# A change to a kernel

A Trainium2 kernel in Tile. Each change is traced through the code before it is run; then its result is given, and at the end why.

## The inputs

From the reference program:

~~~python
D_MODEL = 1024
BATCH = 1
SEQ = 512
DEPTH = 2
EPS = 1e-6
SSD_HEAD_DIM = 64
SSD_INNER = D_MODEL
SSD_HEADS = SSD_INNER // SSD_HEAD_DIM
SSD_GROUPS = 2
SSD_STATE = 128
SSD_CONV = 4
SSD_CHUNK = 128
SSD_XBC = SSD_INNER + 2 * SSD_GROUPS * SSD_STATE
MLA_HEADS = D_MODEL // 128
MLA_NOPE = 128
MLA_ROPE = 64
MLA_V = 128
MLA_Q_LORA = D_MODEL // 2
MLA_KV_LORA = D_MODEL // 4
MLA_QBLOCK = 128
ROPE_THETA = 10000.0
GDN_HEAD_K = 128
GDN_HEAD_V = 128
GDN_V_HEADS = D_MODEL // GDN_HEAD_V
GDN_QK_HEADS = GDN_V_HEADS // 2
GDN_CONV = 4
GDN_CHUNK = 64
GDN_QK = GDN_QK_HEADS * GDN_HEAD_K
GDN_VW = GDN_V_HEADS * GDN_HEAD_V
GDN_QKV = 2 * GDN_QK + GDN_VW
N_BRANCH = 3
D_FF = 4 * D_MODEL
IN_SIZES = (SSD_INNER, SSD_XBC, SSD_HEADS, MLA_Q_LORA, MLA_KV_LORA, MLA_ROPE,
            GDN_QKV, GDN_VW, GDN_V_HEADS, GDN_V_HEADS, N_BRANCH * D_MODEL)
kernel_name = 'hybrid_ssd_mla_gdn_parallel_block'
~~~

The reference program's inputs, by name, type and shape:

~~~text
x: float32 [1, 512, 1024]
positions: int32 [1, 512]
norm1_g: float32 [2, 1024]
w_in: float32 [2, 1024, 9568]
ssd_conv_w: float32 [2, 4, 1536]
ssd_conv_b: float32 [2, 1536]
ssd_dt_bias: float32 [2, 16]
ssd_a_log: float32 [2, 16]
ssd_d: float32 [2, 16]
ssd_norm_g: float32 [2, 1024]
mla_q_norm_g: float32 [2, 512]
mla_w_uq: float32 [2, 512, 1536]
mla_kv_norm_g: float32 [2, 256]
mla_w_ukv: float32 [2, 256, 2048]
gdn_conv_w: float32 [2, 4, 2048]
gdn_dt_bias: float32 [2, 8]
gdn_a_log: float32 [2, 8]
gdn_norm_g: float32 [2, 128]
w_ssd_out: float32 [2, 1024, 1024]
w_mla_out: float32 [2, 1024, 1024]
w_gdn_out: float32 [2, 1024, 1024]
w_out: float32 [2, 1024, 1024]
norm2_g: float32 [2, 1024]
w_up: float32 [2, 1024, 4096]
w_down: float32 [2, 4096, 1024]
final_norm_g: float32 [1024]
~~~

## The kernel

This version passes the check below. Parts that the changes do not touch are left out, as marked.

~~~python
import itertools
from contextlib import ExitStack, contextmanager
import numpy as np
import concourse.bass as bass
import concourse.tile as tile
from concourse import mybir
from concourse._compat import with_exitstack
F32 = mybir.dt.float32
F32R = mybir.dt.float32r
BF16 = mybir.dt.bfloat16
I32 = mybir.dt.int32
AF = mybir.ActivationFunctionType
ALU = mybir.AluOpType
AX = mybir.AxisListType
PSUM = bass.MemoryType.PSUM
DRAM = bass.MemoryType.DRAM
P = 128
S = 512
T = S // P
D = 1024
KD = D // P
EPS = 1e-6
O_SZ, O_XBC, O_DT, O_CQ, O_CKV, O_KR = 0, 1024, 2560, 2576, 3088, 3344
O_GQ, O_GK, O_GV, O_GZ, O_GB, O_GA, O_GATE = 3408, 3920, 4432, 5456, 6480, 6488, 6496
NBLK = 6
HALVES = (slice(0, S // 2), slice(S // 2, S))
PARAMS = ('gdn_conv_w', 'ssd_conv_w', 'ssd_conv_b', 'norm1_g', 'ssd_norm_g', 'mla_q_norm_g', 'mla_kv_norm_g',
          'gdn_norm_g', 'norm2_g')
ROWS = ('ssd_dt_bias', 'gdn_dt_bias', 'ssd_a_log', 'gdn_a_log', 'ssd_d')
# ... lines 30 to 44 left out
    inv = 10000.0 ** (-(np.arange(0, 64, 2).astype(np.float64)) / 64.0)
# ... lines 46 to 50 left out
def hybrid_kernel(ctx, tc, a, out, depth=2, taps=None):
# ... lines 52 to 54 left out
    def mk(pl, shape, dt, tag, bufs=None):
        return pl.tile(shape, dt, tag=tag, name=f"{tag}_{next(uid)}", bufs=bufs)
    def tap(name, ap):
        if taps and name in taps:
            sync.dma_start(taps[name], ap)
    def f32(ap):
        return ap.bitcast(F32)
    def bc_mid(ap, n):
        sh = list(ap.shape)
        return ap.unsqueeze(1).to_broadcast([sh[0], n] + sh[1:])
    def bc_last(ap, n):
        sh = list(ap.shape)
        return ap.unsqueeze(len(sh)).to_broadcast(sh + [n])
    cst = ctx.enter_context(tc.tile_pool(name="cst", bufs=1))
    sp = ctx.enter_context(tc.tile_pool(name="sp", bufs=1))
    wp = ctx.enter_context(tc.tile_pool(name="wp", bufs=4))
    lp = ctx.enter_context(tc.tile_pool(name="lp", bufs=1))
    ps_acc = ctx.enter_context(tc.tile_pool(name="ps_acc", bufs=4, space=PSUM))
    ps_sm = ctx.enter_context(tc.tile_pool(name="ps_sm", bufs=3, space=PSUM))
    dr = ctx.enter_context(tc.tile_pool(name="dr", bufs=1, space=DRAM))
    def acc_bank():
        return mk(ps_acc, [P, 512], F32, "acc")
    def y_bank():
        return mk(ps_sm, [P, 512], F32, "yt", 1)
    def sm_bank():
        return mk(ps_sm, [P, 512], F32, "sm")
    cm = a["cmats"]
    ct = mk(cst, [P, NBLK * P + 80], F32, "ct")
    def blk(i):
        return ct[:, i * P : (i + 1) * P]
# ... lines 85 to 95 left out
    def load_constants():
        sync.dma_start(ct[:, P : NBLK * P], cm[:, P : NBLK * P])
        sync.dma_start(inv_c, cm[:, (NBLK + 2) * P : (NBLK + 2) * P + 2])
        dve.tensor_copy(id_b, ident)
# ... lines 100 to 125 left out
    def split_half(raw, hold=None):
        n = raw.shape[1]
        hi, lo = hold or (mk(wp, [P, n], F32R, "whi"), mk(wp, [P, n], F32R, "wlo"))
        with tc.high_priority():
            act.copy(hi, raw)
            dve.tensor_tensor(lo, raw, f32(hi), ALU.subtract)
        return hi, lo
    def weights(w2d, c0, n, K, hold=None):
        kt = min(1024 // n, K // P)
        step = 512 // n
        for k0 in range(0, K // P, kt):
            raw = mk(wp, [P, kt * n], F32, "wraw", 2)
            sync.dma_start(raw.rearrange("p (k n) -> p k n", n=n),
                           w2d[k0 * P : (k0 + kt) * P, c0 : c0 + n].rearrange("(k p) n -> p k n", p=P))
            for q in range(0, kt, step):
                hi, lo = split_half(raw[:, q * n : (q + step) * n], hold and hold[k0 + q])
                v = lambda x: x.rearrange("p (k n) -> p k n", n=n)
                yield k0 + q, v(hi), v(lo)
    def mm3(o, ah, al, bh, bl, start, stop, more=False):
        pe.matmul(o, ah, bh, start=start, stop=False, skip_group_check=more)
        pe.matmul(o, ah, bl, start=False, stop=False, skip_group_check=more)
        pe.matmul(o, al, bh, start=False, stop=stop, skip_group_check=more)
    def dense_F(gen, cols, K, xh, xl, mid=None, banks=None):
        pss = banks or [acc_bank() for _ in cols]
        last = K // P - 1
        if mid:
            gen = list(gen)
            for i, hf in enumerate(HALVES):
                for ps, c in zip(pss, cols):
                    for k0, wh, wl in gen:
                        for k in range(wh.shape[1]):
                            kk = k0 + k
                            mm3(ps[:, hf], wh[:, k, c], wl[:, k, c], xh[kk][:, hf], xl[kk][:, hf], kk == 0, kk == last)
                if i == 0:
                    mid()
            return pss
        for k0, wh, wl in gen:
            for ps, c in zip(pss, cols):
                for k in range(wh.shape[1]):
                    a_, b_ = wh[:, k, c], wl[:, k, c]
                    mm3(ps[: a_.shape[1], :], a_, b_, xh[k0 + k], xl[k0 + k], k0 + k == 0, k0 + k == last)
        return pss
    def tiles(n):
        return [slice(i, i + P) for i in range(0, n, P)]
    def dense_T(gen, n, K, xh, xl, evac, cols=lambda w: w, mid=None, hook=None):
        pss = [acc_bank()[:, :n] for _ in range(T)]
        last = K // P - 1
        def part(w, ts):
            k0, wh, wl = w
            for t in ts:
                tok = slice(t * P, (t + 1) * P)
                for k in range(wh.shape[1]):
                    kk = k0 + k
                    mm3(pss[t], xh[kk][:, tok], xl[kk][:, tok], cols(wh[:, k, :]), cols(wl[:, k, :]), kk == 0, kk == last)
        if hook:
            gen = list(gen)
            for t in range(T):
                for w in gen:
                    part(w, (t,))
                evac(t, pss[t])
                hook(t)
            return
        if mid:
            lead = [next(gen) for _ in range(4)]
            for w in lead:
                part(w, (0, 1))
            mid()
            for w in lead:
                part(w, (2, 3))
        for w in gen:
            part(w, range(T))
        for t in range(T):
            evac(t, pss[t])
    def split_act(hi, lo, src):
        with tc.high_priority(30):
            act.copy(hi, src)
            dve.tensor_tensor(lo, src, f32(hi), ALU.subtract)
    def split_gain(hi, lo, ps, g):
        act.activation(hi, ps, AF.Copy, scale=g)
        dve.scalar_tensor_tensor(lo, ps, g, f32(hi), ALU.mult, ALU.subtract)
    def rsq(o, ss, scale, eps, exp=None):
        dve.tensor_scalar(o, ss, scale, eps, ALU.mult, ALU.add)
        pool.tensor_tensor(o, o, (exp if exp is not None else nhalf)[:, : o.shape[1]], ALU.pow)
    def silu2(o, x):
        act.activation(o, x, AF.Tanh, scale=0.5)
        dve.scalar_tensor_tensor(o, o, 1.0, x, ALU.add, ALU.mult)
    def hilo_tags(pl, base, n=KD, w=S):
        return ([mk(pl, [P, w], F32R, f"{base}h{k}") for k in range(n)],
                [mk(pl, [P, w], F32R, f"{base}l{k}") for k in range(n)])
    def square(o, x, pl, tag, bufs=2):
        jk = mk(pl, [P, 512], F32, tag, bufs)
        act.activation(jk, x, AF.Square, accum_out=o)
    def row_scale(ss):
        rs = mk(sp, [P, 1], F32, "nrs", 4)
        dve.tensor_tensor(rs, ss[:, 0:1], ss[:, 1:2], ALU.add)
        rsq(rs, rs, 1.0 / D, EPS)
        return rs
    def norm_half(i, xs, ssq, gcol, pl, hs, ls, tag="xr", bufs=4):
        xr = []
        for t in (2 * i, 2 * i + 1):
# ... lines 226 to 235 left out
    def load_params(ly):
        pc = mk(sp, [P, 155], F32, "pc", 2)
        prow = mk(sp, [P, 64], F32, "prow", 2)
        if ly == 0:
            act.dma_start(pc, a["pcols"][ly])
        else:
            sync.dma_start(pc, a["pcols"][ly])
            sync.dma_start(prow, a["prows"][ly].partition_broadcast(P))
        return pc, prow
    h_pool = ExitStack()
    hpl = h_pool.enter_context(tc.tile_pool(name="hp", bufs=1, reuse_waits="tile"))
# ... lines 247 to 249 left out
    def in_order(start):
        last = {}
        for i in nc.cur_bb.bb.instructions[start:]:
            if i.engine in last:
                tc.add_manual_dep(i, last[i.engine], mybir.DependencyInfo(mybir.DependencyClass.NoSync, mybir.DependencyReason.DATA),
                                  reason="in_order")
            last[i.engine] = i.name
        return [next(i for i in reversed(nc.cur_bb.bb.instructions) if i.engine == e.engine) for e in (act, dve)]
# ... lines 258 to 262 left out
    def spin(n):
        for i in range(n):
            pe.matmul(ps_warm, warm[:, :P], warm, start=True, stop=True)
# ... lines 266 to 273 left out
    def load_x(t):
        for i in range(2):
            hf = slice(i * 512, (i + 1) * 512)
            sync.dma_start(xt[:, t, hf], xsrc[t * P : (t + 1) * P, hf])
    def load_w(i):
        sync.dma_start(raws[i].rearrange("p (k n) -> p k n", n=512),
                       a["w_in"][0][2 * i * P : (2 * i + 2) * P, O_CQ : O_CQ + 512].rearrange("(k p) n -> p k n", p=P))
    def squares(t):
        for i in range(2):
            square(ssq[t][:, i : i + 1], xt[:, t, i * 512 : (i + 1) * 512], hpl, "hj")
        rs[t] = row_scale(ssq[t])
    def scale(t):
        xr[t] = mk(hpl, [P, D], F32, "xr", 4)
        dve.tensor_scalar(xr[t], xt[:, t], rs[t], None, ALU.mult)
    def split_w(*ks):
        for k in ks:
            hi, lo = split_half(raws[k // 2][:, k % 2 * 512 : k % 2 * 512 + 512], hold[k])
            first[k] = hi, lo
    def turn(g):
        banks = [sm_bank() for _ in range(3)] + [y_bank()]
        tok = HALVES[g]
        for b in range(4):
            for q in range(2):
                for j in range(2):
                    c = q * 256 + j * P
                    pe.transpose(banks[b][:, c : c + P], xr[2 * g + j][:, (b + 4 * q) * P : (b + 4 * q + 1) * P], ident)
        def put(*ks):
            for k in ks:
                split_gain(xh[k][:, tok], xl[k][:, tok], banks[k % 4][:, k // 4 * 256 : k // 4 * 256 + 256], params[0][:, 124 + k : 125 + k])
        piece[g] = put
    def products(ts, *ks):
        for k in ks:
            for t in ts:
                tok = slice(t * P, (t + 1) * P)
                mm3(cq_ps[t], xh[k][:, tok], xl[k][:, tok], *first[k], k == 0, k == KD - 1)
# ... lines 309 to 346 left out
    for ly in range(depth):
# ... lines 348 to 354 left out
        def behind():
            with ExitStack() as es:
                for i in ends if ly == 0 else ():
                    es.enter_context(tc.issue_after(i))
                yield
# ... lines 360 to 368 left out
            def second_half():
                norm_half(1, [xt[:, t] for t in range(T)], ssq, lambda k: col(g_n1 + k), xpl, xh, xl)
# ... lines 371 to 373 left out
        ml = mp.enter_context(tc.tile_pool(name="ml", bufs=1, reuse_waits="tile"))
# ... lines 375 to 423 left out
        def cum_rows(pl):
# ... lines 425 to 436 left out
            W = mk(pl, [P, T, P], F32R, "cw")
            M = mk(pl, [P, T, 4, P], F32R, "cm")
# ... lines 439 to 448 left out
        def seg_exp(pl, o, t, h0):
            w = mk(pl, [P, P], F32R, "sg", 2)
            dve.tensor_scalar(w, f32(cum[0][:, t]), sel[:, h0 // 4 : h0 // 4 + 1], None, ALU.mult)
            ps = sm_bank()
            pe.matmul(ps, w, cum[1][:, t].rearrange("p i l -> p (i l)"), start=True, stop=True)
            of = o.rearrange("p i l -> p (i l)")
            act.activation(of, ps, AF.Relu, scale=-1.0)
            act.activation(of, of, AF.Exp, scale=-1.0)
        mixed = [None] * KD
        def out_proj(w2d, br, yh, yl, pl, part=range(4)):
            for dp in part:
                tg = []
                for ps in dense_F(weights(w_in, O_GATE + br * D + dp * 256, 256, D), tiles(256), D, xh, xl):
                    t_ = mk(pl, [P, S], F32, "cva", 2)
                    act.activation(t_, ps, AF.Tanh, scale=0.5)
                    tg.append(t_)
                for j, ps in enumerate(dense_F(weights(w2d, dp * 256, 256, D), tiles(256), D, yh, yl)):
                    d = 2 * dp + j
                    if mixed[d] is None:
                        mixed[d] = mk(lp, [P, S], F32, "mix", 8)
                        dve.scalar_tensor_tensor(mixed[d], tg[j], 1.0, ps, ALU.add, ALU.mult)
                    else:
                        dve.scalar_tensor_tensor(tg[j], tg[j], 1.0, ps, ALU.add, ALU.mult)
                        dve.tensor_tensor(mixed[d], mixed[d], tg[j], ALU.add)
# ... lines 473 to 491 left out
        def ck_out(t, ps):
            act.copy(ck_tok[t], ps[:, :256])
            dve.tensor_copy(kr[:, t], bc_mid(ps[:, 256:320], 2))
            dve.tensor_copy(sv[:, t], ps[:, 320:352])
# ... lines 496 to 499 left out
        def rope(src):
            sw_ = mk(lp, [P, S], F32, "mix", 8)
            for i in range(4):
                act.dma_start(sw_[32 * i : 32 * i + 32], src[32 * (i ^ 1) : 32 * (i ^ 1) + 32])
            ta = mk(lp, [P, S], F32, "mix", 8)
            dve.tensor_tensor(ta, src, cosT, ALU.mult)
            dve.tensor_tensor(sw_, sw_, sinT, ALU.mult)
            dve.tensor_tensor(ta, ta, sw_, ALU.add)
            return ta
        kd = mk(lp, [P, S], F32, "mix", 8)
        ps = sm_bank()
        for t in range(T):
            pe.transpose(ps[:, t * P : (t + 1) * P], kr[:, t].rearrange("p i n -> p (i n)"), ident)
        act.copy(kd, ps)
        kpe = rope(kd)
        kph = mk(ml, [P, S], F32R, "kph")
        kps = mk(ml, [P, S], F32R, "kps")
        act.copy(kph, kpe)
        act.copy(kps[:64], kpe[:64])
        dve.tensor_tensor(kps[64:], kpe[64:], f32(kph[64:]), ALU.subtract)
        pts = [mk(ml, [P, S], F32R, f"pt{i}") for i in range(2)]
# ... lines 521 to 525 left out
        scale = (128 + 64) ** -0.5
        yh, yl = hilo_tags(lp, "y")
        for hp in range(4):
            def q_weights():
                for k0 in (0, 2):
# ... lines 531 to 533 left out
                    for k in range(2):
# ... lines 535 to 538 left out
                        pv = lambda x: x[:, 256:].rearrange("p (h n) -> p h n", h=2)
                        act.copy(nv(hi), rv[:, :, :P])
                        act.copy(pv(hi), rv[:, :, P:])
                        dve.tensor_tensor(nv(lo), rv[:, :, :P], f32(nv(hi)), ALU.subtract)
                        dve.tensor_tensor(pv(lo), rv[:, :, P:], f32(pv(hi)), ALU.subtract)
                        yield k0 + k, hi.unsqueeze(1), lo.unsqueeze(1)
            *pq, pp = dense_F(q_weights(), tiles(384), 512, cqh, cql)
            def head_tiles(pss, nm, c=None):
                res = []
                for ps in pss:
                    hi = mk(ml, [P, S], F32R, nm + "h", 3)
                    lo = mk(ml, [P, S], F32R, nm + "l", 3)
                    if c is None:
                        split_act(hi, lo, ps)
                    else:
                        act.mul(hi, ps, c)
                        dve.scalar_tensor_tensor(lo, ps, c, f32(hi), ALU.mult, ALU.subtract)
                    res.append((hi, lo))
                return res
            qs = head_tiles(pq, "q", scale)
            qp = mk(ml, [P, S], F32, "qp")
            act.mul(qp, pp, scale)
# ... lines 561 to 565 left out
            for j in range(2):
                half, other = (slice(64 * i, 64 * i + 64) for i in (j, 1 - j))
                act.copy(qps[j][half], qr[half])
                dve.tensor_tensor(qpl[j][half], qr[half], f32(qps[j][half]), ALU.subtract)
                act.copy(qps[j][other], qd[other])
            wkv = list(weights(a["mla_w_ukv"][ly], hp * 512, 512, 256))
            with tc.high_priority(30):
                ks = head_tiles(dense_F(wkv, [slice(0, P), slice(256, 256 + P)], 256, ckh, ckl), "k")
            vs = [[mk(ml, [P, T, P], F32R, nm, 2) for nm in ("vh", "vl")] for _ in range(2)]
            def ev(t, ps):
                for j in range(2):
                    split_act(*(x[:, t, :] for x in vs[j]), ps[:, j * P : (j + 1) * P])
            dense_T(wkv, 256, 256, ckh, ckl, ev, lambda w: w.rearrange("p (h n) -> p h n", h=2)[:, :, P:])
            for j in range(2):
                qh, ql = qs[j]
                kh, kl = ks[j]
                pn = []
                for t in range(T):
# ... lines 584 to 586 left out
                    o = ps[:, :n]
                    pe.matmul(o, qh[:, tok], kh[:, :n], start=True, stop=False)
                    pe.matmul(o, qh[:, tok], kl[:, :n], start=False, stop=False)
                    pe.matmul(o, ql[:, tok], kh[:, :n], start=False, stop=False)
                    pe.matmul(o, qps[j][:, tok], kps[:, :n], start=False, stop=False)
                    pe.matmul(o, qpl[j][:, tok], kph[:, :n], start=False, stop=False)
                    pe.matmul(ps[:, t * P : n], id_b, am_b[:, : n - t * P], start=False, stop=True)
                    n = (t + 1) * P
                    o = ps[:, :n]
                    mx = mk(sp, [P, 1], F32, "mx", 8)
                    dve.tensor_reduce(mx, o, AX.X, ALU.max, negate=True)
                    pt_ = mk(ml, [P, (t + 1) * P], F32, f"pn{t}", 2)
                    sm = mk(sp, [P, 1], F32, "sme", 8)
                    act.activation(pt_[:, :n], o, AF.Exp, bias=mx, accum_out=sm)
                    dve.reciprocal(sm, sm)
                    dve.tensor_scalar(pt_[:, :n], pt_[:, :n], sm, None, ALU.mult)
                    pn.append(pt_)
                po = y_bank()
                for kbs in ((0,), (1,), (3, 2)):
# ... lines 606 to 611 left out
                    if len(kbs) == 1:
# ... lines 613 to 615 left out
                        parts = [(kbs[0], kbs[0] * P, 0)]
                    else:
                        th, tl = pts
                        split_act(th[:, P:], tl[:, P:], ps[:, :n])
                        parts = [(2, 2 * P, 2 * P), (3, 2 * P, 0)]
                    for kb, c0, c in parts:
                        v_h, v_l = (x[:, kb, :] for x in vs[j])
                        o = po[:, c0:]
                        w = S - c0
                        pe.matmul(o, v_h, th[:, c : c + w], start=kb == 0, stop=False)
                        pe.matmul(o, v_h, tl[:, c : c + w], start=False, stop=False)
                        pe.matmul(o, v_l, th[:, c : c + w], start=False, stop=kb == T - 1)
                split_act(yh[2 * hp + j], yl[2 * hp + j], po)
                tap(f"oT{2 * hp + j}", f32(yh[2 * hp + j]))
            if hp == 0:
                dec, ndec, beta, dtq, dsk, g24 = step_sizes()
        mp.close()
        y_mla = (yh, yl)
        def conv_silu(pl, ps, taps_, bias, o):
            acc = mk(pl, [P, S], F32, "cva", 2)
            with tc.high_priority():
                if bias is None:
                    act.activation(acc, ps, AF.Copy, scale=taps_[3])
                else:
                    act.activation(acc, ps, AF.Identity, scale=taps_[3], bias=bias)
                for d in (1, 2, 3):
                    dve.scalar_tensor_tensor(acc[:, d:], ps[:, : S - d], taps_[3 - d], acc[:, d:], ALU.mult, ALU.add)
                silu2(o, acc)
        def silu_T(pl, c0, o):
            dense_T(weights(w_in, c0, 512, D), 512, D, xh, xl, lambda t, ps: silu2(o[:, t, :], ps))
        bp = ExitStack()
        br = bp.enter_context(tc.tile_pool(name="br", bufs=1, reuse_waits="tile"))
        def ssd_group(g, yh, yl):
            h0 = 8 * g
            xs = mk(br, [P, T, 512], F32, "tok", 5)
            z = mk(br, [P, T, 512], F32, "tok", 5)
            bt = mk(br, [P, S], F32, "ft", 6)
            ctl = mk(br, [P, S], F32, "ft", 6)
            btok = mk(br, [P, T, P], F32, "kt", 2)
            def conv(ps, c, o):
                conv_silu(br, ps, [sconv(j, c) for j in range(4)], col(sconv_b + c), o)
            for which, c in ((bt, 8 + g), (ctl, 10 + g)):
                (ps,) = dense_F(weights(w_in, O_XBC + c * P, P, D), tiles(P), D, xh, xl)
                conv(ps, c, which)
            ps = sm_bank()
            for t in range(T):
                pe.transpose(ps[:, t * P : (t + 1) * P], bt[:, t * P : (t + 1) * P], ident)
            act.activation(btok.rearrange("p t n -> p (t n)"), ps, AF.Copy, scale=0.25)
            for cp in range(2):
                for j, pj in enumerate(dense_F(weights(w_in, O_XBC + 512 * g + 256 * cp, 256, D), tiles(256), D, xh, xl)):
                    xf = mk(br, [P, S], F32, "ft4", 2)
                    conv(pj, 4 * g + 2 * cp + j, xf)
                    ps = sm_bank()
                    for t in range(T):
                        pe.transpose(ps[:, t * P : (t + 1) * P], xf[:, t * P : (t + 1) * P], ident)
                    act.copy(xs[:, :, (2 * cp + j) * P : (2 * cp + j + 1) * P], ps.rearrange("p (t n) -> p t n", t=T))
            silu_T(br, O_SZ + 512 * g, z)
            hv8 = lambda x: x.rearrange("p (h n) -> p h n", h=8)
            ss = mk(sp, [P, T], F32, "sss")
            st = None
            for t in range(T):
                tok = slice(t * P, (t + 1) * P)
                e2 = [mk(br, [P, 4, P], F32, "eE", 2) for _ in range(2)]
                for q in range(2):
                    seg_exp(br, e2[q], t, h0 + 4 * q)
                ps = sm_bank()
                pe.matmul(ps[:, :P], bt[:, tok], ctl[:, tok], start=True, stop=True)
                cb = mk(br, [P, P], F32, "gk", 2)
                dve.scalar_tensor_tensor(cb, ps[:, :P], 0.25, incl, ALU.mult, ALU.mult)
                for e in e2:
                    dve.tensor_tensor(e, e, bc_mid(cb, 4), ALU.mult)
                xd = mk(br, [P, 512], F32, "wk0")
                dve.tensor_tensor(hv8(xd), hv8(xs[:, t, :]), bc_last(dtq[:, t, h0 : h0 + 8], 64), ALU.mult)
                py = sm_bank()
                for h in range(8):
                    pe.matmul(py[:, h * 64 : (h + 1) * 64], e2[h // 4][:, h % 4, :], xd[:, h * 64 : (h + 1) * 64], start=True, stop=True)
                y = mk(br, [P, 512], F32, "wk1")
                dve.tensor_tensor(hv8(y), hv8(xs[:, t, :]), bc_last(dsk[:, h0 : h0 + 8], 64), ALU.mult)
                dve.tensor_tensor(y, y, py, ALU.add)
                if t > 0:
                    po = sm_bank()
                    pe.matmul(po, ctl[:, tok], st, start=True, stop=True)
                    y2 = mk(br, [P, 512], F32, "wk2")
                    dve.tensor_tensor(hv8(y2), hv8(po), bc_last(dec[:, 0, t, h0 : h0 + 8], 64), ALU.mult)
                    dve.tensor_tensor(y, y, y2, ALU.add)
                if t < T - 1:
                    xe = mk(br, [P, 512], F32, "wk3")
                    dve.tensor_tensor(hv8(xe), hv8(xd), bc_last(dec[:, 1, t, h0 : h0 + 8], 64), ALU.mult)
                    pst = sm_bank()
                    pe.matmul(pst, btok[:, t, :], xe, start=True, stop=True)
                    sn = mk(br, [P, 512], F32, "st", 2)
                    if t == 0:
                        act.copy(sn, pst)
                    else:
                        dve.tensor_tensor(hv8(sn), hv8(st), bc_last(dec[:, 2, t, h0 : h0 + 8], 64), ALU.mult)
                        dve.tensor_tensor(sn, sn, pst, ALU.add)
# ... lines 712 to 719 left out
            for c in range(4):
                k = 4 * g + c
                ps = y_bank()
                for t in range(T):
                    pe.transpose(ps[:, t * P : (t + 1) * P], z[:, t, c * P : (c + 1) * P], ident)
                split_gain(yh[k], yl[k], ps, col(g_ssd + k))
                tap(f"yssd{k}", f32(yh[k]))
        hv = lambda x: x.rearrange("p (h n) -> p h n", h=4)
        prs = lambda x: x.rearrange("p (i j) n -> p i j n", i=2)
        bc_j = lambda x: x.unsqueeze(2).to_broadcast([P, 2, 2, P])
        def gconv_silu(ps, c, o):
            conv_silu(br, ps, [gconv(j, c) for j in range(4)], None, o)
        def key_tiles(c0):
            res = [mk(br, [P, S], F32, "ft", 6) for _ in range(2)]
            for i, ps in enumerate(dense_F(weights(w_in, O_GQ + c0 * P, 256, D), tiles(256), D, xh, xl)):
                gconv_silu(ps, c0 + i, res[i])
            return res
        def gdn_matrix(u):
# ... lines 738 to 741 left out
            for t in range(T):
                tok = slice(t * P, (t + 1) * P)
                pg = sm_bank()
                for i in range(2):
                    pe.matmul(pg[:, i * P : (i + 1) * P], kT[i][:, tok], kT[i][:, tok], start=True, stop=True)
                gk = mk(br, [P, 2, P], F32, f"wk{t}")
                for i in range(2):
                    dve.scalar_tensor_tensor(gk[:, i], hv(pg)[:, i], 1.0, ident, ALU.mult, ALU.mult, accum_out=ssq[:, i, t : t + 1])
                dve.tensor_tensor(gk, hv(pg)[:, 0:2], bc_mid(nstrict, 2), ALU.mult)
                gks.append(gk)
            dve.tensor_scalar(ssq, ssq, 4.0 * EPS, None, ALU.add)
            ork = mk(sp, [P, 2, T], F32, "gork", 2)
# ... lines 754 to 762 left out
            for t in range(T):
                e = mk(br, [P, 4, P], F32, "eE", 2)
                seg_exp(br, e, t, hd0)
                sync.dma_start(d_e[u, t], e.rearrange("p i l -> p (i l)"))
# ... lines 767 to 775 left out
            return kT, ork, cc, cd, nt
        def gdn_blocks(nts):
            nb, xb = (mk(br, [P, 32, 32], F32, n) for n in ("bA", "bB"))
            sync.dma_start(nb, d_n.rearrange("u h b i j -> (u h b) i j"))
            xf = xb.rearrange("p i j -> p (i j)")
            pool.memset(xf, 0.0)
            pool.memset(xf[:, ::33], 1.0)
            for m in range(31):
                pd = mk(br, [P, 31 - m, m + 1], F32, "gQ", 2)
                dve.tensor_tensor(pd, bc_last(nb[:, m, m + 1 :], m + 1), bc_mid(xb[:, m, : m + 1], 31 - m), ALU.mult)
                dve.tensor_tensor(xb[:, m + 1 :, : m + 1], xb[:, m + 1 :, : m + 1], pd, ALU.add)
            xbt = nb
            dve.tensor_copy(xbt, xb.rearrange("p i j -> p j i"))
            sync.dma_start(d_x.rearrange("u h b i j -> (u h b) i j"), xb)
            sync.dma_start(d_y.rearrange("u h b i j -> (u h b) i j"), xbt)
            xs = [mk(br, [P, 16, 64], F32, n) for n in ("bA", "bB")]
            for u in range(2):
                pool.memset(xs[u][:32, :, 32:], 0.0)
                for b, c in ((0, 0), (1, 32), (2, 0)):
                    sync.dma_start(xs[u][32 * b : 32 * b + 32, :, c : c + 32], d_x[u][:, b].rearrange("h i j -> i h j"))
                ntf = nts[u].rearrange("p t h n -> p (t h) n")
                for b in range(4):
                    sl = slice(32 * b, 32 * b + 32)
                    sync.dma_start(ntf[sl, :, sl], d_y[u][:, b].rearrange("h i j -> i h j"))
            return xs
        def gdn_inverses(nts, xs):
            N = [nt.rearrange("p t h n -> p (t h) n") for nt in nts]
            EV = [slice(64 * p_, 64 * p_ + 32) for p_ in range(2)]
            OD = [slice(64 * p_ + 32, 64 * p_ + 64) for p_ in range(2)]
            v32 = lambda x: x.rearrange("p (h n) -> p h n", n=32)
            v64 = lambda x: x.rearrange("p (h n) -> p h n", n=64)
            qs, hs = [], [[], []]
            for u in range(2):
                ps = sm_bank()
                q = mk(br, [P, 512], F32, "eE", 2)
                for ev_, od in zip(EV, OD):
                    for i in range(16):
                        pe.matmul(ps[od, i * 32 : (i + 1) * 32], N[u][ev_, i, od], xs[u][ev_, i, :32], start=True, stop=True)
                act.copy(q[OD[0]], ps[OD[0]])
                dve.tensor_copy(q[OD[1]], ps[OD[1]])
                qs.append(q)
            for u in range(2):
                ps = sm_bank()
                q = qs[u]
                for p_, (ev_, od) in enumerate(zip(EV, OD)):
                    for i in range(16):
                        c = slice(i * 32, (i + 1) * 32)
                        pe.matmul(ps[ev_, c], q[od, c], N[u][od, i, od], start=True, stop=True)
                        if p_ == 0:
                            pe.matmul(ps[od, c], N[u][od, i, od], q[od, c], start=True, stop=True)
                dve.tensor_copy(xs[u][OD[0], :, :32], v32(ps[OD[0]]))
                for ev_, od in zip(EV, OD):
                    act.copy(N[u][ev_, :, od], v32(ps[ev_]))
            for u in range(2):
                for i0 in (0, 8):
                    ps = sm_bank()
                    q = mk(br, [P, 512], F32, "eE", 2)
                    for i in range(8):
                        pe.matmul(ps[64:, i * 64 : (i + 1) * 64], N[u][:64, i0 + i, 64:], xs[u][:64, i0 + i, :], start=True, stop=True)
                    (dve.tensor_copy if i0 else act.copy)(q[64:], ps[64:])
                    ps = sm_bank()
                    for i in range(8):
                        pe.matmul(ps[:64, i * 64 : (i + 1) * 64], q[64:, i * 64 : (i + 1) * 64], N[u][64:, i0 + i, 64:], start=True, stop=True)
                    act.copy(N[u][:64, i0 : i0 + 8, 64:], v64(ps[:64]))
        def gdn_unit(u, kT, ork, cc, cd, Yt, yh, yl):
            hd0 = 16 + 4 * u
            qT = key_tiles(2 * u)
            pss = sm_bank()
            for i in range(2):
                sq = mk(br, [P, S], F32, "ft4", 2)
                act.activation(sq, qT[i], AF.Square)
                for t in range(T):
                    pe.matmul(pss[:, i * T + t : i * T + t + 1], sq[:, t * P : (t + 1) * P], ones[:, 0:1], start=True, stop=True)
            ssq = mk(sp, [P, 2, T], F32, "gss", 2)
            dve.tensor_scalar(ssq.rearrange("p i t -> p (i t)"), pss[:, :8], 4.0 * EPS, None, ALU.add)
            rq = mk(sp, [P, 2, T], F32, "grq", 2)
            pool.tensor_tensor(rq.rearrange("p i t -> p (i t)"), ssq.rearrange("p i t -> p (i t)"), nhalf[:, :8], ALU.pow)
            ktok = [mk(br, [P, T, P], F32, "kt", 2) for i in range(2)]
            for i in range(2):
                ps = sm_bank()
                for t in range(T):
                    pe.transpose(ps[:, t * P : (t + 1) * P], kT[i][:, t * P : (t + 1) * P], ident)
                act.copy(ktok[i].rearrange("p t n -> p (t n)"), ps)
            v = mk(br, [P, T, 512], F32, "tok", 5)
            gz = mk(br, [P, T, 512], F32, "tok", 5)
            for i in range(2):
                for j, pj in enumerate(dense_F(weights(w_in, O_GV + (4 * u + 2 * i) * P, 256, D), tiles(256), D, xh, xl)):
                    h = 2 * i + j
# ... lines 864 to 874 left out
            for t in range(T):
                tok = slice(t * P, (t + 1) * P)
                Y = Yt[:, t]
                e = mk(br, [P, 4, P], F32, "eE", 2)
                sync.dma_start(e.rearrange("p i l -> p (i l)"), d_e[u, t])
                pg = sm_bank()
                for i in range(2):
                    pe.matmul(pg[:, i * P : (i + 1) * P], kT[i][:, tok], qT[i][:, tok], start=True, stop=True)
                gk = mk(br, [P, 2, P], F32, "gk", 2)
                dve.tensor_tensor(gk, hv(pg)[:, 0:2], bc_mid(incl, 2), ALU.mult)
# ... lines 885 to 887 left out
                if t > 0:
                    pk = sm_bank()
                    for i in range(2):
                        pe.matmul(pk[:, i * 256 : (i + 1) * 256], kT[i][:, tok], st[:, i * 256 : (i + 1) * 256], start=True, stop=True)
                    for h in range(4):
                        dve.scalar_tensor_tensor(hv(r)[:, h], hv(pk)[:, h], ndec[:, t, 4 * u + h : 4 * u + h + 1], hv(r)[:, h], ALU.mult, ALU.add)
                pw = sm_bank()
                prev = None
                for h in (3, 2, 1, 0):
                    m = pe.matmul(pw[:, h * P : (h + 1) * P], Y[:, h, :], r[:, h * P : (h + 1) * P], start=True, stop=True)
                    if prev is not None:
                        tc.add_manual_dep(m.ins, prev, mybir.DependencyInfo(mybir.DependencyClass.NoSync, mybir.DependencyReason.DATA),
# ... lines 900 to 904 left out
                if t < T - 1:
# ... lines 906 to 909 left out
                    for i in range(2):
                        pe.matmul(pS[:, i * 256 : (i + 1) * 256], ktok[i][:, t, :], vd[:, i * 256 : (i + 1) * 256], start=True, stop=True)
                    sn = mk(br, [P, 512], F32, "st", 2)
                    if t == 0:
                        act.copy(sn, pS)
                    else:
                        for h in range(4):
                            dve.scalar_tensor_tensor(hv(sn)[:, h], hv(st)[:, h], hdec(2, t, h), hv(pS)[:, h], ALU.mult, ALU.add)
                po = sm_bank()
                for h in range(4):
                    pe.matmul(po[:, h * P : (h + 1) * P], pt_[:, h, :], vn[:, h * P : (h + 1) * P], start=True, stop=True)
                o = mk(br, [P, 512], F32, "wk3")
                if t > 0:
                    pq = sm_bank()
                    for i in range(2):
                        pe.matmul(pq[:, i * 256 : (i + 1) * 256], qT[i][:, tok], st[:, i * 256 : (i + 1) * 256], start=True, stop=True)
                    act.copy(o, po)
                    for h in range(4):
                        dve.scalar_tensor_tensor(hv(o)[:, h], hv(pq)[:, h], hdec(0, t, h), hv(o)[:, h], ALU.mult, ALU.add)
                else:
                    act.copy(o, po)
                st = sn
                for h in range(4):
# ... lines 933 to 935 left out
                for j in range(2):
                    dve.tensor_scalar(rqt.rearrange("p (i j) -> p i j", j=2)[:, :, j], rq[:, :, t], 128.0 ** -0.5, None, ALU.mult)
                ms = mk(sp, [P, 4], F32, "gms", 2)
                dve.tensor_tensor(ms, ss[:, t, :], rqt, ALU.mult)
                dve.tensor_tensor(ms, ms, rqt, ALU.mult)
                rsq(ms, ms, 1.0 / 128, EPS)
                dve.scalar_tensor_tensor(ms, ms, 0.5, rqt, ALU.mult, ALU.mult)
                for h in range(4):
                    gzh = hv(gz[:, t, :])[:, h]
                    dve.scalar_tensor_tensor(gzh, gzh, ms[:, h : h + 1], hv(o)[:, h], ALU.mult, ALU.mult)
            for c in range(4):
                k = 4 * u + c
                ps = y_bank()
                for t in range(T):
                    pe.transpose(ps[:, t * P : (t + 1) * P], gz[:, t, c * P : (c + 1) * P], ident)
                split_gain(yh[k], yl[k], ps, col(g_gdn))
                tap(f"ygdn{k}", f32(yh[k]))
        cum[:] = cum_rows(br)
        d_n, d_x, d_y = (mk(dr, [2, 16, 4, 32, 32], F32, n, 2) for n in ("d_n", "d_x", "d_y"))
        d_e = mk(dr, [2, T, P, 512], F32, "d_e", 2)
        mats = [gdn_matrix(u) for u in range(2)]
        nts = [m[4] for m in mats]
        blocks = gdn_blocks(nts)
        ys = hilo_tags(lp, "y")
        ssd_group(0, *ys)
        gdn_inverses(nts, blocks)
        out_proj(a["w_mla_out"][ly], 1, *y_mla, br, (0, 1))
        ssd_group(1, *ys)
        out_proj(a["w_mla_out"][ly], 1, *y_mla, br, (2, 3))
        out_proj(a["w_ssd_out"][ly], 0, *ys, br)
        yg = hilo_tags(lp, "y")
        for u in range(2):
            gdn_unit(u, *mats[u], *yg)
        out_proj(a["w_gdn_out"][ly], 2, *yg, br)
        bp.close()
        h_pool = ExitStack()
        hpl = h_pool.enter_context(tc.tile_pool(name="hp", bufs=1, reuse_waits="tile"))
        h = mk(hpl, [P, T, D], F32, "h")
        for t in range(T):
            sync.dma_start(h[:, t, :], xsrc[t * P : (t + 1) * P, :])
        mh, mlo = hilo_tags(lp, "y")
        for d in range(KD):
            split_act(mh[d], mlo[d], mixed[d])
        last = ly == depth - 1
        hts = [h[:, t] for t in range(T)]
        ssq = [mk(sp, [P, 2], F32, "nss", 4) for _ in range(T)]
        xh, xl = hilo_tags(lp, "x")
        n2 = lambda i, pl, *tag: norm_half(i, hts, ssq, lambda k: col(g_n2 + k), pl, xh, xl, *tag)
        with tc.tile_pool(name="wo", bufs=1, reuse_waits="tile") as wo:
            for c in range(2):
                def ev(t, ps):
                    hs_ = h[:, t, c * 512 : (c + 1) * 512]
                    dve.scalar_tensor_tensor(hs_, ps, 0.5, hs_, ALU.mult, ALU.add)
                    square(ssq[t][:, c : c + 1], hs_, wo, "hj")
                hold = list(zip(*hilo_tags(wo, "w"))) if c == 1 else None
                hook = (lambda t: t == 2 and n2(0, wo, "xr", 2)) if c == 1 else None
                dense_T(weights(a["w_out"][ly], c * 512, 512, D, hold), 512, D, mh, mlo, ev, hook=hook)
        h_ssq = [mk(sp, [P, 2], F32, "nss", 4) for _ in range(T)]
# ... lines 994 to 996 left out
        def finish(t):
            sync.dma_start(hd[t * P : (t + 1) * P, :], h[:, t, :])
        with tc.tile_pool(name="ff", bufs=1, reuse_waits="tile") as fp:
            fk = lambda x: x.rearrange("p (k n) -> p k n", k=2)
            def up(qd, after):
                (yh, yl), mx = hilo_tags(lp, "y"), [mk(lp, [P, S], F32R, "mix", 8) for _ in range(8)]
                fx = [mk(fp, [P, S], F32R, f"fx{i}") for i in range(4)]
                ops = {}
                for i, n in enumerate(("a11", "a12", "a22", "s1")):
                    ops[n] = [(yh[2 * i + e], yl[2 * i + e]) for e in range(2)]
                ops["s2"], ops["s3"] = ([(mx[4 * i + 2 * e], mx[4 * i + 2 * e + 1]) for e in range(2)] for i in range(2))
                ops["s4"] = [(fx[2 * e], fx[2 * e + 1]) for e in range(2)]
                def put(n, e, src):
                    split_act(*(fk(x) for x in ops[n][e]), src)
                def comb(n, e, x, y, op):
                    s = fk(mk(fp, [P, S], F32, "fs", 3))
                    dve.tensor_tensor(s, x, y, op)
                    put(n, e, s)
                    return s
                fs = []
                for c in range(4):
                    f = mk(fp, [P, 2 * S], F32, "f", 4)
                    mid = (lambda: n2(1, fp, "f", 4)) if qd == c == 0 else None
                    banks = None
                    if qd > 0 and c < 2:
                        banks = [sm_bank(), sm_bank() if c else y_bank()]
                    for j, ps in enumerate(dense_F(weights(a["w_up"][ly], qd * 1024 + c * 256, 256, D), tiles(256), D, xh, xl, mid, banks)):
                        act.activation(f[:, j * S : (j + 1) * S], ps, AF.Relu)
                    act.activation(f, f, AF.Square)
                    t0, t1 = (fk(f)[:, :, hf] for hf in HALVES)
                    fs.append((t0, t1))
                    if c < 2:
                        put("a11", c, t0)
                        comb("s3", c, t0, t1, ALU.subtract)
                    else:
                        e = c - 2
                        put("a12", e, t0)
                        s = comb("s1", e, fs[e][1], t1, ALU.subtract)
                        s = comb("s2", e, s, fs[e][0], ALU.subtract)
                        def rest(e=e, t0=t0, t1=t1, s=s):
                            comb("s4", e, t0, s, ALU.add)
                            put("a22", e, t1)
# ... lines 1039 to 1044 left out
                def plus(o, x, y):
                    for q in (slice(0, 1024), slice(1024, 2048)):
                        dve.tensor_tensor(o[:, q], x[:, q], y[:, q], ALU.add)
                def after(c):
                    i, j = ((0, 0), (0, 1), (1, 1), (1, 0))[c]
                    b[i, j] = mk(fp, [P, 4 * 512], F32, f"wr{i}{j}")
                    rows, cols = (slice(o + 512 * e, o + 512 * (e + 1)) for o, e in ((qd * D, i), (0, j)))
                    sync.dma_start(b[i, j].rearrange("p (k n) -> p k n", k=4), a["w_down"][ly][rows, cols].rearrange("(k p) n -> p k n", p=P))
                    if c == 2:
                        b["p1"] = mk(fp, [P, 4 * 512], F32, "wp1")
                        plus(b["p1"], b[0, 0], b[0, 1])
                    if c == 3:
                        plus(b[0, 1], b[0, 1], b[1, 1])
                return b, after
            def down(qd, ops, b, rest):
                x, z = ([acc_bank() for _ in range(2)] for _ in range(2))
                def product(ps, n, raw, start, i, j, op, done):
                    w = []
                    for k in range(4):
                        w.append(split_half(raw(k)))
                        if done == 2 and qd == 3:
                            continue
# ... lines 1067 to 1079 left out
                def mul(ps, n, w, k, t, start):
                    ah, al = (o[:, k % 2 * 256 + t * P : k % 2 * 256 + (t + 1) * P] for o in ops[n][k // 2])
                    mm3(ps[t], ah, al, *w[k], start and k == 0, k == 3, not start)
# ... lines 1083 to 1092 left out
                of = lambda o: lambda k: o[:, k * 512 : (k + 1) * 512]
                product(x, "a11", of(b11), True, 0, 0, ALU.add, 0)
                rest()
                product(z, "s1", of(p1), True, 1, 1, ALU.add, 0)
                p4 = b11
                for q, o in enumerate(halves):
# ... lines 1099 to 1113 left out
            def last_product(ps, op, raw, gb):
                NS = mybir.DependencyInfo(mybir.DependencyClass.NoSync, mybir.DependencyReason.DATA)
# ... lines 1116 to 1120 left out
                def store(r, c, eng=sync):
                    eng.dma_start(out[0][rows(r), c], hr(r, c))
                def add_square(t, c, ss):
                    hs_, n = hr(2 + t, c), c.stop - c.start
                    dve.tensor_tensor(hs_, hs_, ps[t][:, c], ALU.add)
                    jk = mk(fp, [P, S], F32, "fs", 3)
                    if n == 256:
                        dve.scalar_tensor_tensor(jk[:, :n], hs_, 1.0, hs_, ALU.mult, ALU.mult, accum_out=ss)
                    else:
                        act.activation(jk[:, :n], hs_, AF.Square, accum_out=ss)
# ... lines 1131 to 1136 left out
                A, B = slice(0, 256), slice(256, 512)
# ... lines 1138 to 1166 left out
                for i in nc.cur_bb.bb.instructions[start:]:
                    if i.engine in prev:
                        tc.add_manual_dep(i, prev[i.engine], NS, reason="in_order")
# ... lines 1170 to 1176 left out
        if not last:
            xpl = h_pool.enter_context(tc.tile_pool(name="xp", bufs=1, reuse_waits="tile"))
# ... lines 1179 to 1181 left out
_INS = ['x', 'positions', 'w_in', 'mla_w_uq', 'mla_w_ukv', 'w_ssd_out', 'w_mla_out', 'w_gdn_out', 'w_out', 'w_up',
        'w_down', 'final_norm_g']
def lay_out(inputs):
    v = {n: np.asarray(x) for n, x in inputs.items()}
    res = {n: np.ascontiguousarray(v[n]) for n in _INS}
    depth = v["w_in"].shape[0]
    cols = np.concatenate([v[n].reshape(depth, -1, P) for n in PARAMS], axis=1)
    res["pcols"] = np.ascontiguousarray(cols.transpose(0, 2, 1))
    res["prows"] = np.concatenate([v[n] for n in ROWS], axis=1)
    res["w_ck"] = np.concatenate([v["w_in"][:, :, c : c + n] for c, n in ((O_CKV, 256), (O_KR, 64), (O_DT, 16), (O_GA, 8), (O_GB, 8))], axis=2)
    res["cmats"] = shape_constants()
    return res
def kernel(**inputs):
# ... lines 1195 to 1198 left out
    for name, v in lay_out(inputs).items():
        arrays[f"in_{name}_dram"] = v
        args[name] = nc.dram_tensor(f"in_{name}_dram", v.shape, mybir.dt.from_np(v.dtype), kind="ExternalInput").ap()
    out = nc.dram_tensor("out_0_dram", (1, S, D), F32, kind="ExternalOutput").ap()
# ... lines 1203 to 1207 left out
~~~

## The check

Each version is built for the chip and then run in the instruction-level simulator with its race detector on. The run must end, and the outputs must be finite and agree with the reference within bounds. A version can fail by a data race, a semaphore race, a deadlock, NaN or inf, wrong values, a read of memory that it has not written, or a refusal by the build. The simulator fills memory that was never written with NaN and refuses most reads of bytes that still belong to an earlier tile. Tile gives a tile its slot at its first write; tiles of one tag take their slots in the order in which the code first writes them, while other ready work may be reordered; a deadlock over slots is found when the kernel is built.

## Change 1, to the kernel above

~~~diff
--- before.py
+++ after.py
@@ -645,7 +645,7 @@
             dense_T(weights(w_in, c0, 512, D), 512, D, xh, xl, lambda t, ps: silu2(o[:, t, :], ps))
         bp = ExitStack()
         br = bp.enter_context(tc.tile_pool(name="br", bufs=1, reuse_waits="tile"))
-        def ssd_group(g, yh, yl):
+        def ssd_group(g, yh, yl, between):
             h0 = 8 * g
             xs = mk(br, [P, T, 512], F32, "tok", 5)
             z = mk(br, [P, T, 512], F32, "tok", 5)
@@ -657,6 +657,7 @@
             for which, c in ((bt, 8 + g), (ctl, 10 + g)):
                 (ps,) = dense_F(weights(w_in, O_XBC + c * P, P, D), tiles(P), D, xh, xl)
                 conv(ps, c, which)
+                next(between, None)
             ps = sm_bank()
             for t in range(T):
                 pe.transpose(ps[:, t * P : (t + 1) * P], bt[:, t * P : (t + 1) * P], ident)
@@ -669,6 +670,7 @@
                     for t in range(T):
                         pe.transpose(ps[:, t * P : (t + 1) * P], xf[:, t * P : (t + 1) * P], ident)
                     act.copy(xs[:, :, (2 * cp + j) * P : (2 * cp + j + 1) * P], ps.rearrange("p (t n) -> p t n", t=T))
+                next(between, None)
             silu_T(br, O_SZ + 512 * g, z)
             hv8 = lambda x: x.rearrange("p (h n) -> p h n", h=8)
             ss = mk(sp, [P, T], F32, "sss")
@@ -814,6 +816,7 @@
                 act.copy(q[OD[0]], ps[OD[0]])
                 dve.tensor_copy(q[OD[1]], ps[OD[1]])
                 qs.append(q)
+            yield
             for u in range(2):
                 ps = sm_bank()
                 q = qs[u]
@@ -827,12 +830,15 @@
                 for ev_, od in zip(EV, OD):
                     act.copy(N[u][ev_, :, od], v32(ps[ev_]))
             for u in range(2):
-                for i0 in (0, 8):
+                yield
+                qs = [mk(br, [P, 512], F32, "eE", 2) for _ in range(2)]
+                for i0, q in zip((0, 8), qs):
                     ps = sm_bank()
-                    q = mk(br, [P, 512], F32, "eE", 2)
                     for i in range(8):
                         pe.matmul(ps[64:, i * 64 : (i + 1) * 64], N[u][:64, i0 + i, 64:], xs[u][:64, i0 + i, :], start=True, stop=True)
                     (dve.tensor_copy if i0 else act.copy)(q[64:], ps[64:])
+                yield
+                for i0, q in zip((0, 8), qs):
                     ps = sm_bank()
                     for i in range(8):
                         pe.matmul(ps[:64, i * 64 : (i + 1) * 64], q[64:, i * 64 : (i + 1) * 64], N[u][64:, i0 + i, 64:], start=True, stop=True)
@@ -957,10 +963,13 @@
         nts = [m[4] for m in mats]
         blocks = gdn_blocks(nts)
         ys = hilo_tags(lp, "y")
-        ssd_group(0, *ys)
-        gdn_inverses(nts, blocks)
+        ssd_group(0, *ys, iter(()))
+        inv = gdn_inverses(nts, blocks)
+        next(inv)
         out_proj(a["w_mla_out"][ly], 1, *y_mla, br, (0, 1))
-        ssd_group(1, *ys)
+        ssd_group(1, *ys, inv)
+        for _ in inv:
+            pass
         out_proj(a["w_mla_out"][ly], 1, *y_mla, br, (2, 3))
         out_proj(a["w_ssd_out"][ly], 0, *ys, br)
         yg = hilo_tags(lp, "y")
~~~

### Trace

1. The diff, hunk by hunk.
 - `def ssd_group(g, yh, yl, between)`: new argument, no memory touched.
 - In the `for which, c` loop, `next(between, None)` follows each `conv(...)`: two resumptions.
 - In the `for cp` loop, `next(between, None)` stands at the level of `for j`: two more resumptions.
 - `gdn_inverses`, a `yield` after the first `u` loop. The function becomes a generator. Two tiles of tag "eE" (bufs 2, pool `br`) are live across it.
 - `gdn_inverses`, last loop: `yield`, two "eE" tiles made together, 8-matmul groups for i0 = 0 and 8, `yield`, then the second groups. Uses tag "sm" (3 banks), `N[u]` and `xs[u]`.
 - Call site: group 0 gets `iter(())`. `inv` is made and stepped once, `out_proj` part (0, 1) is traced, `ssd_group(1, *ys, inv)` steps it, and `for _ in inv` drains it.

2. Group 0. `next(iter(()), None)` returns None four times, so group 0 traces what it did before. Its "eE" tiles are all last read inside it, by the `py` matmuls. This closes.

3. First `next(inv)`. For u = 0 and 1 the code traces `ps = sm_bank()` and `q = mk(br, [P, 512], F32, "eE", 2)`, the matmuls into `ps[od, ...]`, and `act.copy` / `dve.tensor_copy` into q rows 32:64 and 96:128. It stops at the first yield, Y1, with two "eE" tiles, call them Q0 and Q1. `out_proj` then uses "acc", "cva", "mix" and the weight tags, with no "eE" and no "sm". Nothing there competes for the slots of Q0 and Q1.

4. The generator's stops, counted by hand.
 - Y1: after the first `u` loop.
 - Y2: top of the last loop, u = 0, after the middle `u` loop has run.
 - Y3: u = 0, between the two `zip` loops.
 - Y4: top, u = 1, after the second half of u = 0.
 - Y5: u = 1, between the two `zip` loops.
 - End: after the second half of u = 1.
 From Y1 five resumptions are needed to reach the end. `ssd_group` gives four.

5. Resumption 1, after `bt`: the middle loop reads `qs[0]`, `qs[1]`, that is Q0 and Q1, and writes `xs[u][OD[0]]` and `N[u][ev_, :, od]`. Does the later rebinding of `qs` disturb it? No: `q = qs[u]` has been evaluated for both u before `qs = [mk(...) ...]` runs. Q0 and Q1 have their last readers here.

6. Resumption 2, after `ctl`: Q2 and Q3 for u = 0. Their first writes, `(dve.tensor_copy if i0 else act.copy)(q[64:], ps[64:])`, wait for the releases of Q0 and Q1, whose readers are earlier in trace order and need only "sm" tiles that are also earlier. It stops at Y3.

7. Resumption 3, after cp = 0: `pe.matmul(ps[:64, ...], q[64:, ...], N[u][64:, i0 + i, 64:])` reads Q2 and Q3, and `act.copy(N[u][:64, i0 : i0 + 8, 64:], ...)` writes the block. Does the new order, both first halves before either second half, change values? The first half for i0 = 8 reads `N[u][:64, 8..15, 64:]`, while the second half for i0 = 0 writes indices 0..7. They are disjoint, so the values are the same. It stops at Y4.

8. Resumption 4, after cp = 1: u = 1, first half. Q4 and Q5 take both "eE" slots when Q2 and Q3 are released. It stops at Y5. The readers of Q4 and Q5 are the second-half matmuls for u = 1, not yet traced.

9. What does `ssd_group(1)` trace before the drain? `silu_T` uses "acc" banks. Then, at t = 0, `e2 = [mk(br, [P, 4, P], F32, "eE", 2) for _ in range(2)]`, call them E0 and E1, in the same tag with 2 slots. A tile gets its slot at its first write, which for E0 is `act.activation(of, ps, AF.Relu, scale=-1.0)` in `seg_exp`. The slots in tag order are Q4, Q5, then E0, E1. E0 therefore needs Q4 or Q5 released. A release depends on all accessors of the tile, so on the matmuls of the second half for u = 1, which are traced only by `for _ in inv: pass`, after the whole group.

10. Can the scheduler move those later matmuls ahead of E0? Other ready work may be reordered, so trace position alone does not prove a cycle. What do they need? They write `ps = sm_bank()`, tag "sm", 3 slots, first written in code order. The "sm" tiles ahead of it, from t = 0 of group 1, are:
 - S0, the `seg_exp` matmul for E0. It is written, and its reader is the Relu into E0, which is blocked, so it holds a slot.
 - S1, the `seg_exp` matmul for E1. It is likewise held.
 - S2, `ps[:, :P]` from `bt` and `ctl`. It is read by the DVE into `cb`, tag "gk", which does not need E0, so it can be released.
 - S3, `py`. Its first write is `pe.matmul(py[:, h * 64 : ...], e2[h // 4][:, h % 4, :], xd[...])`, which reads E0.
 S3 cannot be first written before E0 is, and the drain's "sm" tiles come after S3 and after all the later ones of t = 0..3.

11. The cycle, closed: the Relu write of E0 waits for the release of Q4 (or Q5). That release waits for a second-half matmul of u = 1. That matmul waits for its "sm" tile, which comes after `py` in the tag. The first write of `py` reads E0. No printed line offers a third "eE" slot: every maker of this tag passes bufs 2. The left-out lines of `ssd_group` (712 to 719) come after `py` of the first trip and after the first write of E0. The left-out lines elsewhere cannot trace the readers of Q4 and Q5 sooner, since those exist only in the generator body printed here.

12. Would the old code have met this? There `gdn_inverses` ran as a whole between the groups. Each q was read by matmuls traced before the next "eE" tile, and no "eE" tile of `ssd_group` lay between a q and its reader. The hazard comes from the yield at Y5 together with four resumptions.

13. Remaining places. `nts` and `blocks`: `gdn_unit` reads `nt` after the drain, so the finished inverse would be the one read. "bA" and "bB" tiles have no other maker between `gdn_blocks` and the drain in the printed lines. The first half writes `ps[64:]` and copies it into `q[64:]`, and the second half reads only `q[64:]` of q, writes `ps[:64]` and copies only `ps[:64]`, so no unwritten bytes are read. `act.copy` and `dve.tensor_copy` from PSUM to SBUF in fp32 are legal on those engines. The name `inv` is new in this scope and is consumed only as the generator. No tag grows, so no space question arises.

14. Weighing. Values, operands and spaces close. One fault remains, and it does not depend on timing: Q4 and Q5 hold both "eE" slots while E0 and E1 must be written ahead of the "sm" tiles that would free them. Slot deadlocks are found when the kernel is built, ahead of any simulator check, so the expected first failure is a deadlock reported by the build, in the first layer at t = 0 of `ssd_group(1)`.

Verdict before the run: it deadlocks (chance of passing: 3 in 100).

### Result

The version deadlocked.

~~~text
DeadlockException: Deadlock detected!
Tile wk0_1018_4469 (needed by I-4470, InstTensorTensor from kernel.py::690) is waiting for a slot of tag 'wk0' of pool 'br' (bufs=1); all of that tag's slots are held by wk0_1003_4426.
Tile wk1_1020_4480 (needed by I-4481, InstTensorTensor from kernel.py::695) is waiting for a slot of tag 'wk1' of pool 'br' (bufs=1); all of that tag's slots are held by wk1_1005_4437.
Tile eE_995_4406 (needed by I-4412, InstActivation from kernel.py::455) is waiting for a slot of tag 'eE' of pool 'br' (bufs=2); all of that tag's slots are held by eE_966_4235, eE_967_4236.
Tile sg_1029_4500 (needed by I-4501, InstTensorScalarPtr from kernel.py::451) is waiting for a slot of tag 'sg' of pool 'br' (bufs=2); all of that tag's slots are held by sg_1012_4451, sg_1014_4457.
Tile cva_1159_5158 (needed by I-5159, InstActivation from kernel.py::463) is waiting for a slot of tag 'cva' of pool 'br' (bufs=2); all of that tag's slots are held by cva_1133_5010, cva_1134_5012.
Tile acc_1161_5162 (needed by I-5170, InstMatmult from kernel.py::145) is waiting for a slot of tag 'acc' of pool 'ps_acc' (bufs=4); all of that tag's slots are held by acc_1135_5014, acc_1136_5015, acc_1147_5088, acc_1148_5089.
Tile whi_1169_5200 (needed by I-5202, InstTensorCopy from kernel.py::130) is waiting for a slot of tag 'whi' of pool 'wp' (bufs=4); all of that tag's slots are held by whi_1143_5052, whi_1145_5068, whi_1164_5166, whi_1166_5182.
Tile wraw_1180_5272 (needed by I-5273, InstDMACopy from kernel.py::138) is waiting for a slot of tag 'wraw' of pool 'wp' (bufs=2); all of that tag's slots are held by wraw_1168_5198, wraw_1175_5238.
If the tiles on a line above must be live at the same time, raise bufs= for their tag or give some of them another tag.
  line 1212, in kernel: with tile.TileContext(nc) as tc:
~~~

## Trying a fix

Step 11 found this fault: `eE_966` and `eE_967` are Q4 and Q5, holding both slots, and `eE_995` is E0, blocked at I-4412, line 455. The generator needs a fifth resumption before `ssd_group(1)` makes `e2`; placing it after `silu_T` keeps the interleaving.

~~~diff
--- before.py
+++ after.py
@@ -673,4 +673,5 @@
                 next(between, None)
             silu_T(br, O_SZ + 512 * g, z)
+            next(between, None)
             hv8 = lambda x: x.rearrange("p (h n) -> p h n", h=8)
             ss = mk(sp, [P, T], F32, "sss")
~~~

Five resumptions now reach the generator's end, so the second halves of u = 1 take their "sm" banks ahead of S0 and free Q4 and Q5 before E0. `silu_T` needs only "acc", weight tiles and `z`, so it cannot block them. Group 0 gets one more None, and the final drain becomes empty. No tag or space total grows. The remaining risk is a second fault in later code that the build never reached. Chance of passing: 92 in 100.

The patched version passed the check.

The run confirms that five resumptions before `e2` end the deadlock, and that no second fault stops the check; the patched version was not run on a chip. The patch cures the fault. Four interleaved resumptions stay as they were, and the last is traced after `silu_T` instead of after the group, so the u = 1 second halves no longer trail the token loop. `for _ in inv` now finds nothing left. No other printed place needs mending.

## Why change 1 failed

The rule that decides the case is stated with the check: a tile gets its slot at its first write, and first writes of one tag keep code order. The two "eE" slots come from the code. Before the change `gdn_inverses` ran whole between the groups, so every q had its readers traced before the next `ssd_group` wrote an "eE" tile.

On a chip. The build stops while the instructions are being ordered, so no program exists and nothing reaches a chip.

The trace in hindsight. The forecast was right, and by the real cause. Steps 4 and 8 to 11 decided it, and they hold.

Step 12 is false in "Each q was read by matmuls traced before the next "eE" tile": the old first loop makes two "eE" tiles, for u = 0 and u = 1, before the middle loop reads either, and the old last loop traced each pair of matmul groups in turn. Its conclusion stands, because the whole function was traced before the next group.

The result settles that other ready work could not free the slots. "In the first layer" in step 14 is not named by the message. No second fault was claimed, and the patched version showed none.

To carry over. When a helper becomes a generator stepped from another function, count its stops against the `next` calls, and check at each stop which tiles still lack their readers. If they fill a tag that the host function uses next, check whether those readers also need a tag whose earlier tiles depend on it.
